# A change to a kernel

A Trainium2 kernel in Tile for eight cores. Each change is traced through the code before it is run; then its result is given, and at the end why.

## The inputs

From the reference program:

~~~python
D_MODEL = 2048
BATCH = 1
SEQ = 256
DEPTH = 1
GRID_W = 64
CTX_LEN = 256
D_CONV = 2048
CONV_WIDTH = 31
D_RNN = 2048
RNN_BLOCKS = 16
RNN_BW = D_RNN // RNN_BLOCKS
SHORT_CONV = 4
LRU_C = 8.0
EPS = 1e-6
SPLITS = [D_CONV, 2 * D_CONV, 3 * D_CONV, 3 * D_CONV + D_RNN, 3 * D_CONV + 2 * D_RNN,
          3 * D_CONV + 2 * D_RNN + D_MODEL]
D_IN = 3 * D_CONV + 2 * D_RNN + 2 * D_MODEL
RX0 = 3 * D_CONV
RX1 = RX0 + D_RNN
kernel_name = "hybrid_conformer_rglru_dit_block"
_drawn_inputs = setup_float32
def setup_float32(seed: int = 0) -> dict:
    key = jax.random.key(0)
    ks = jax.random.split(key, 24)
    f32 = jnp.float32
    nrm = lambda k, shape, s: jax.random.normal(k, shape, f32) * s
    a0 = jax.random.uniform(ks[20], (DEPTH, 2, D_RNN), f32, 0.9, 0.999)
    s0 = a0 ** (1.0 / LRU_C)
    return {
        "x": nrm(ks[0], (BATCH, SEQ, D_MODEL), 1.0),
        "c": nrm(ks[1], (BATCH, D_MODEL), 1.0),
        "ctx": nrm(ks[2], (BATCH, CTX_LEN, D_MODEL), 1.0),
        "c_ctx": nrm(ks[3], (D_MODEL,), 1.0),
        "w_ada": nrm(ks[4], (DEPTH, D_MODEL, 3 * D_MODEL), 0.5 * D_MODEL ** -0.5),
        "b_ada": nrm(ks[5], (DEPTH, 3 * D_MODEL), 0.01),
        "norm_g": 1.0 + nrm(ks[6], (DEPTH, D_MODEL), 0.05),
        "w_in": nrm(ks[7], (DEPTH, D_MODEL, D_IN), D_MODEL ** -0.5),
        "b_in": nrm(ks[8], (DEPTH, D_IN), 0.01),
        "conv_dw": nrm(ks[9], (DEPTH, CONV_WIDTH, D_CONV), CONV_WIDTH ** -0.5),
        "conv_dw_b": nrm(ks[10], (DEPTH, D_CONV), 0.01),
        "conv_ln_g": 1.0 + nrm(ks[11], (DEPTH, D_CONV), 0.05),
        "conv_ln_b": nrm(ks[12], (DEPTH, D_CONV), 0.01),
        "w_conv_out": nrm(ks[13], (DEPTH, D_CONV, D_MODEL), D_CONV ** -0.5),
        "rnn_conv": nrm(ks[14], (DEPTH, 2, SHORT_CONV, D_RNN), SHORT_CONV ** -0.5),
        "rnn_conv_b": nrm(ks[15], (DEPTH, 2, D_RNN), 0.01),
        "rnn_w_r": nrm(ks[16], (DEPTH, 2, RNN_BLOCKS, RNN_BW, RNN_BW), RNN_BW ** -0.5),
        "rnn_b_r": nrm(ks[17], (DEPTH, 2, D_RNN), 0.01),
        "rnn_w_i": nrm(ks[18], (DEPTH, 2, RNN_BLOCKS, RNN_BW, RNN_BW), RNN_BW ** -0.5),
        "rnn_b_i": nrm(ks[19], (DEPTH, 2, D_RNN), 0.01),
        "rnn_lam": jnp.log(s0) - jnp.log1p(-s0),
        "w_rnn_out": nrm(ks[21], (DEPTH, D_RNN, D_MODEL), D_RNN ** -0.5),
        "w_o": nrm(ks[22], (DEPTH, D_MODEL, D_MODEL), D_MODEL ** -0.5),
        "final_g": 1.0 + nrm(ks[23], (D_MODEL,), 0.05),
    }
def setup_float32(seed=0):
    import zlib
    import numpy as np
    out = dict(_drawn_inputs(seed))
    spreads = {}
    factors = {'b_ada': 4.516,
     'norm_g': 3.827,
     'b_in': 6.527,
     'conv_dw_b': 8.0,
     'conv_ln_g': 8.0,
     'conv_ln_b': 61.501,
     'rnn_conv_b': 7.09,
     'rnn_b_r': 64.0,
     'rnn_b_i': 51.813}
    for name, (base, spread) in spreads.items():
        noise = np.random.default_rng([zlib.crc32(name.encode()), seed]).standard_normal(out[name].shape)
        drawn = base * np.exp(spread * noise) if base else spread * noise
        out[name] = __import__('jax').numpy.asarray(drawn.astype(out[name].dtype))
    for name, factor in factors.items():
        out[name] = (out[name] * factor).astype(out[name].dtype)
    return out
def setup_inputs():
    return {k: jnp.asarray(v).astype(jnp.bfloat16) for k, v in setup_float32(0).items()}
~~~

## The kernel

This version passes the check below. Lines that stand in the diff are not repeated here, as marked.

~~~python
import math
import concourse.bass as bass
from concourse import mybir
from concourse.masks import make_identity
AX = ("core_a", "core_b", "hbm")
BF = mybir.dt.bfloat16
F32 = mybir.dt.float32
I32 = mybir.dt.int32
ACT = mybir.ActivationFunctionType
ALU = mybir.AluOpType
GROUPS = [list(range(8))]
# ... lines 12 to 17 stand in the diff
N_ROWS = 26
def input_shard_spec():
    return {
        "x": (None, None, AX),
        "ctx": (None, None, AX),
        "norm_g": (None, AX),
        "conv_dw": (None, None, AX),
        "conv_dw_b": (None, AX),
        "conv_ln_g": (None, AX),
        "conv_ln_b": (None, AX),
        "w_conv_out": (None, None, AX),
        "rnn_conv": (None, None, None, AX),
        "rnn_conv_b": (None, None, AX),
        "rnn_w_r": (None, None, AX, None, None),
        "rnn_b_r": (None, None, AX),
        "rnn_w_i": (None, None, AX, None, None),
        "rnn_b_i": (None, None, AX),
        "rnn_lam": (None, None, AX),
        "w_rnn_out": (None, None, AX),
        "w_o": (None, None, AX),
        "final_g": (AX,),
    }
def kernel(tc, ins, outs):
    nc = tc.nc
    out = outs[0]
    V, S, P, T = nc.vector, nc.scalar, nc.gpsimd, nc.tensor
    with (
        tc.sbuf_pool(name="sb", bufs=1) as sb,
        tc.sbuf_pool(name="wp", bufs=7) as wp,
        tc.psum_pool(name="pmm", bufs=6) as pmm,
        tc.psum_pool(name="psm", bufs=2) as psm,
        tc.manual_schedule(),
    ):
        def st(shape, dt, name):
            return sb.tile(shape, dt, name=name)
        def mm():
            return pmm.tile([128, 512], F32, name="mm")
        def small():
            return psm.tile([128, 512], F32, name="sm")
        ss_s, ss_r = st([128, 4], F32, "ss_s"), st([128, 8, 4], F32, "ss_r")
        xT = [st([128, 2, 256], BF, f"xT{i}") for i in range(2)]
        hn = [st([128, 8, 2, 258 - 2 * i], BF, f"hn{i}") for i in range(2)]
        g_s, g_r = st([128, 2, 2], F32, "g_s"), st([128, 8, 2, 2], F32, "g_r")
        h0_s, h0_r = st([128, 2, 2], F32, "sh_s"), st([128, 8, 2, 2], F32, "sh_r")
        ln_s, ln_r = st([128, 4], F32, "ln_s"), st([128, 8, 4], F32, "ln_r")
        v_s, v_r = st([128, 2, 256], BF, "v_s"), st([128, 8, 2, 256], BF, "v_r")
        h_s, h_r = st([128, 2, 256], BF, "h_s"), st([128, 8, 2, 256], BF, "h_r")
        y_s = [st([128, 2, 128], BF, f"y_s{i}") for i in range(2)]
        y_r = [st([128, 8, 2, 128], BF, f"y_r{i}") for i in range(2)]
        f_s = [st([128, 129], F32, f"f_s{i}") for i in range(2)]
        f_r = [st([128, 8, 129], F32, f"f_r{i}") for i in range(2)]
        recvs = [ss_r, hn[0], hn[1], g_r, h0_r, ln_r, v_r, h_r, y_r[0], y_r[1], f_r[0], f_r[1]]
        loads = []
        def hold(later, earlier, reason):
            tc.add_manual_dep(
                later.ins, earlier.ins.name,
                mybir.DependencyInfo(mybir.DependencyClass.Sync, mybir.DependencyReason.DATA), reason=reason)
        def load(dst, src, depth=None, after=None):
            d = nc.sync.dma_start(out=dst, in_=src)
            if depth and len(loads) >= depth:
                hold(d, loads[-depth], "keep the DMA queue short")
            if after is not None:
                hold(d, after, "leave the DMA queue to the send before")
            loads.append(d)
            return d
        pid = nc.sync.partition_id()
        col = pid * 256
        crow = st([32, 128], BF, "crow")
        xs = [st([128, 2, 256], BF, f"xs{i}") for i in range(2)]
        S.dma_start(out=xs[0][:], in_=ins["x"][0].rearrange("(t p) c -> p t c", p=128))
        S.dma_start(out=xs[1][:], in_=ins["ctx"][0].rearrange("(t p) c -> p t c", p=128))
        S.dma_start(out=crow[0:16, :], in_=ins["c"][0].rearrange("(k p) -> k p", p=128))
        wada_v = ins["w_ada"][0].rearrange("(k p) n -> p k n", p=128)
        win_v = ins["w_in"][0].rearrange("(k p) n -> p k n", p=128)
        wada, win = {}, {}
        def wtile():
            return wp.tile([128, 16, 256], BF, name="w")
        def load_cols(dst, view, off, parts, depth, after=None):
            n = 16 // parts
            for h in range(parts):
                src = view[:, h * n:(h + 1) * n, :] if off is None else view[:, h * n:(h + 1) * n, bass.ds(off, 256)]
                load(dst[:, h * n:(h + 1) * n, :], src, depth, after if h == 0 else None)
        def load_ada(seg, parts=4, depth=4, after=None):
            wada[seg] = wtile()
            load_cols(wada[seg], wada_v, col + seg * 2048, parts, depth, after)
        def load_win(seg, parts=4, depth=4, after=None):
            win[seg] = wtile()
            load_cols(win[seg], win_v, col + seg * 2048, parts, depth, after)
        erow = st([N_EARLY, 256], BF, "erow")
        prow = st([N_ROWS, 256], BF, "prow")
        def load_rows(*names):
            for nm in names:
                r, n = {"norm_g": (R_NG, 1), "conv_dw": (R_DW, 31), "conv_dw_b": (R_DWB, 1), "conv_ln_g": (R_LNG, 1),
                        "conv_ln_b": (R_LNB, 1), "rnn_conv": (R_RC, 8), "rnn_conv_b": (R_RCB, 2), "rnn_b_r": (R_BR, 2),
                        "rnn_b_i": (R_BI, 2), "rnn_lam": (R_LAM, 2), "b_in": (R_BIN, 7), "b_ada": (R_BADA, 3)}[nm]
                src = ins[nm]
                if nm == "rnn_conv":
                    src = src[0].rearrange("a b n -> (a b) n")
                elif nm in ("b_in", "b_ada"):
                    src = src[0].rearrange("(s n) -> s n", n=2048)[0:n, bass.ds(col, 256)]
# ... lines 118 to 124 stand in the diff
            if h == 0:
                nc.sync.dma_start(out=crow[16:32, :], in_=ins["c_ctx"][:].rearrange("(k p) -> k p", p=128))
            if h == 2:
                load_rows("b_ada")
        S.preload_act_table_set(SET_LN_EXP)
        ident = st([128, 128], BF, "ident")
        make_identity(nc, ident[:])
        load_rows("norm_g", "conv_dw")
        cst = st([128, 4], F32, "cst")
        V.memset(cst[:, 0:1], EPS)
        V.memset(cst[:, 1:2], 1.0 + 2.0 ** -23)
        V.memset(cst[:, 2:3], math.log(0.5))
        eps_c, one_c, lnh_c = cst[:, 0:1], cst[:, 1:2], cst[:, 2:3]
        vpad = st([128, 2, 4, 94], BF, "vpad")
        V.memset(vpad[:], 0.0)
        xpad = st([128, 2, 2, 262], BF, "xpad")
# ... lines 141 to 148 stand in the diff
            slot = iter(cc.sems)
            pending = []
            def gather(dst, src, pat, after=None, wait=True):
                sem = next(slot)
                if after is not None:
                    hold(nc.gpsimd.engine_nop(), after, "send behind this")
                inc = cc.remote_dma_broadcast_einops(dst[:], src[:], remote_sem=sem, repeat=pat)
                if wait:
                    cc.wait_inc(sem, inc, acquire=[dst[:]])
                else:
                    pending.append((sem, inc, dst))
            def await_(i):
                sem, inc, dst = pending[i]
                cc.wait_inc(sem, inc, acquire=[dst[:]])
            junk = st([128, 256], BF, "junk")
            junk2 = st([128, 256], BF, "junk2")
            for t in range(2):
                V.scalar_tensor_tensor(junk2[:], in0=xs[0][:, t, :], scalar=1.0, in1=xs[0][:, t, :], op0=ALU.mult,
                                       op1=ALU.mult, accum_out=ss_s[:, t:t + 1])
                S.activation(junk[:], xs[1][:, t, :], ACT.Square, accum_out=ss_s[:, 2 + t:3 + t])
            ps = small()
            psb = ps[:].bitcast(BF)
            for j in range(2):
                for t in range(2):
                    T.transpose(psb[:, j * 256 + t * 128:j * 256 + (t + 1) * 128],
                                xs[0][:, t, j * 128:(j + 1) * 128], ident[:])
            xt_done = V.tensor_copy(xT[0][:], psb[:, 0:512].rearrange("p (j f) -> p j f", j=2))
            gather(ss_r, ss_s, "R p f -> S p R f", wait=False)
            ps = small()
            psb = ps[:].bitcast(BF)
            T.transpose(psb[:, 0:32], crow[:], ident[0:32, 0:32])
            ce = st([128, 32], F32, "ce")
            S.activation(ce[:], psb[:, 0:32], ACT.Exp, scale=-1.0)
            V.tensor_scalar(ce[:], ce[:], 1.0, None, op0=ALU.add)
            cr = st([128, 32], F32, "cr")
            cr_done = V.reciprocal(cr[:], ce[:])
            gather(hn[0][:, :, :, 0:256], xT[0], "R p j f -> S p R j f", after=cr_done, wait=False)
# ... lines 186 to 192 stand in the diff
            ss_t = st([128, 4], F32, "ss_t")
            V.tensor_reduce(ss_t[:], ss_r[:].rearrange("p r s -> p s r"), axis=mybir.AxisListType.X, op=ALU.add)
            rstd = st([128, 4], F32, "rstd")
            S.activation(rstd[:], ss_t[:], ACT.Ln, bias=eps_c, scale=1.0 / 2048)
            S.activation(rstd[:], rstd[:], ACT.Exp, scale=-0.5)
            rdx = st([128, 256], BF, "rdx")
            for t in range(2):
                V.tensor_scalar(rdx[:, t * 128:(t + 1) * 128], ident[:], rstd[:, t:t + 1], None, op0=ALU.mult)
            psr = small()
            T.matmul(psr[:, 0:256], ones_b[:], rdx[:], start=True, stop=True)
            rsx = st([128, 256], BF, "rsx")
            V.tensor_copy(rsx[:], psr[:, 0:256])
            epar = st([128, 2, N_EARLY], F32, "epar")
            ps = small()
            psb = ps[:].bitcast(BF)
            for j in range(2):
                T.transpose(psb[:, j * 64:j * 64 + N_EARLY], erow[:, j * 128:(j + 1) * 128], ident[0:N_EARLY, 0:N_EARLY])
            V.tensor_copy(epar[:], psb[:, 0:128].rearrange("p (j r) -> p j r", j=2)[:, :, 0:N_EARLY])
            def epr(row, j):
                return epar[:, j, row:row + 1]
            ngs = st([128, 2, 1], F32, "ngs")
            V.tensor_scalar(ngs[:], epar[:, :, R_BADA + 1:R_BADA + 2], 1.0, None, op0=ALU.add)
            diag = [st([128, 31, 128], BF, f"diag{j}") for j in range(2)]
            def make_diag(j, lo, hi):
                for tap in range(lo, hi):
                    if j == 0:
                        S.activation(diag[j][:, tap, :], ident[:], ACT.Copy, scale=epr(R_DW + tap, j))
                    else:
# ... lines 221 to 234 stand in the diff
            xh = st([128, 2, 256], BF, "xh")
            ps = small()
            psb = ps[:].bitcast(BF)
            for t in range(2):
                V.tensor_scalar(xh[:, t, :], xs[1][:, t, :], rstd[:, 2 + t:3 + t], None, op0=ALU.mult)
            for j in range(2):
# ... lines 241 to 248 stand in the diff
            await_(1)
            gather(g_r, g_s, "R p j f -> S p R j f")
            def modulate(i, who, k0=0):
                res = []
                for k, e in enumerate(who, k0):
# ... lines 254 to 264 stand in the diff
                        res.append((V if e == "V" else P).tensor_scalar(t_, t_, g_, None, op0=ALU.mult))
                return res
            def shift(seg, po, nw):
                for j in range(2):
                    for k in range(16):
                        T.matmul(po[:, j * 2:j * 2 + nw], win[seg][:, k, j * 128:(j + 1) * 128], shb[:, k, 0:nw],
                                 start=k == 0, stop=k == 15)
            def bias(ps, seg, j, half=True):
                b = st([128, 1], F32, f"b{seg}{j}")
                if half:
                    V.tensor_scalar(b[:], ps, pr(R_BIN + seg, j), 0.5, op0=ALU.add, op1=ALU.mult)
                else:
                    V.tensor_scalar(b[:], ps, pr(R_BIN + seg, j), None, op0=ALU.add)
                return b[:]
            def proj(seg, i=0, interleave=False, n=257, ks=range(16), pss=None):
                pss = pss or [mm(), mm()]
                order = [(k, j) for k in ks for j in range(2)] if interleave else [
                    (k, j) for j in range(2) for k in range(16)]
                for k, j in order:
# ... lines 284 to 303 stand in the diff
            psb = ps[:].bitcast(BF)
            for j in range(2):
                T.transpose(psb[:, j * 64:j * 64 + N_ROWS], prow[:, j * 128:(j + 1) * 128], ident[0:N_ROWS, 0:N_ROWS])
            V.tensor_copy(par[:], psb[:, 0:128].rearrange("p (j r) -> p j r", j=2)[:, :, 0:N_ROWS])
            V.tensor_scalar(hpar[:], par[:], 0.5, None, op0=ALU.mult)
            def pr(row, j):
                return par[:, j, row:row + 1]
            def hp(row, j):
                return hpar[:, j, row:row + 1]
            lam = par[:, :, R_LAM:R_LAM + 2]
            sp1, sp2 = st([128, 2, 2], F32, "sp1"), st([128, 2, 2], F32, "sp2")
            kk = st([128, 2, 2], F32, "kk")
            V.scalar_tensor_tensor(sp1[:], in0=lam, scalar=-1.0, in1=lam, op0=ALU.mult, op1=ALU.max)
            S.activation(sp1[:], sp1[:], ACT.Exp, scale=-1.0)
# ... lines 318 to 336 stand in the diff
            load_win(SEG_ZC)
            load_win(SEG_ZR)
            load_win(SEG_GC)
            load_win(SEG_GR)
            wco = wtile()
            load_cols(wco, ins["w_conv_out"][0].rearrange("(k p) n -> p k n", p=128), None, 4, 4)
# ... lines 343 to 380 stand in the diff
            pg = proj(SEG_G)
            for j in range(2):
                tg = st([128, 256], BF, f"tg{j}")
# ... lines 384 to 393 stand in the diff
                    for dst, w, row in ((tr_t, wr, R_BR), (ti_t, wi, R_BI)):
                        ps = mm()
# ... lines 396 to 401 stand in the diff
            a1s = {}
            def decay_a(d, j):
                a1s[d, j] = st([128, 512], F32, f"a1{d}{j}")
                q = tr_t[d, j]
                S.activation(a1s[d, j][:], q[:], ACT.Exp, bias=kk[:, j, d:d + 1], scale=kk[:, j, d:d + 1])
                (V if d == 0 else P).tensor_tensor(q[:], a1s[d, j][:], a1s[d, j][:], op=ALU.mult)
            def decay_b(d, j):
                q = tr_t[d, j]
                S.activation(q[:], q[:], ACT.Ln, bias=one_c, scale=-1.0)
                S.activation(q[:], q[:], ACT.Exp, bias=lnh_c, scale=0.5)
            def scan(d, j):
                a1, h = a1s[d, j], bts[d, j]
                P.tensor_tensor(h[:], h[:], tr_t[d, j][:], op=ALU.mult)
                if d == 0:
                    V.tensor_tensor_scan(h[:], a1[:], h[:], 0.0, op0=ALU.mult, op1=ALU.add)
                else:
                    V.tensor_tensor_scan(h[:, 0:256][:, ::-1], a1[:, 0:256][:, ::-1], h[:, 0:256][:, ::-1], 0.0,
                                         op0=ALU.mult, op1=ALU.add)
# ... lines 420 to 438 stand in the diff
                    sl = vc[:, j, t * 128:(t + 1) * 128]
                    T.matmul(ps[:, 0:128], sl, sl, start=j == 0, stop=j == 1)
                for j in range(2):
                    T.matmul(ps[:, 128:129], vc[:, j, t * 128:(t + 1) * 128], ones_b[:, 0:1], start=j == 0, stop=j == 1)
                V.tensor_copy(ln_s[:, 2 * t:2 * t + 1], ps[:, 128:129])
                jk = st([128, 128], BF, f"jk{t}")
# ... lines 445 to 452 stand in the diff
            load_cols(wro, ins["w_rnn_out"][0].rearrange("(k p) n -> p k n", p=128), None, 4, 4, tot_done)
            wo = wtile()
            load_cols(wo, ins["w_o"][0].rearrange("(k p) n -> p k n", p=128), None, 4, 4)
            tv = tot[:].rearrange("p (t s) -> p s t", s=2)
            mr = st([128, 2, 2], F32, "mr")
            m2 = st([128, 2], F32, "m2")
            var = st([128, 2], F32, "var")
            V.tensor_scalar(mr[:, 0, :], tv[:, 0, :], 1.0 / 2048, None, op0=ALU.mult)
# ... lines 461 to 489 stand in the diff
            szr = [st([128, 256], BF, f"szr{j}") for j in range(2)]
            for j in range(2):
                S.activation(szr[j][:], pzr[j][:, 0:256], ACT.Silu, bias=bias(pzr[j][:, 256:257], SEG_ZR, j, False))
            for j in range(2):
                hs = st([128, 256], F32, f"hs{j}")
                P.tensor_tensor(hs[:], bts[0, j][:, 256:512], bts[1, j][:, 256:512], op=ALU.add)
                V.tensor_tensor(h_s[:, j, :], hs[:], szr[j][:], op=ALU.mult)
            gather(h_r, h_s, "R p j f -> S p R j f")
            pgc = proj(SEG_GC)
            tcg = [st([128, 256], BF, f"tcg{j}") for j in range(2)]
# ... lines 500 to 509 stand in the diff
                    T.matmul(psg[:, j:j + 1], wada[2][:, k, j * 128:(j + 1) * 128], cT[:, k, 0:1], start=k == 0, stop=k == 15)
            gtp, gtd, gtw = st([128, 2], F32, "gtp"), st([128, 256], BF, "gtd"), st([128, 256], BF, "gtw")
            for j in range(2):
# ... lines 513 to 518 stand in the diff
            for h in range(4):
                wv = wo[:, h * 4:(h + 1) * 4, :]
                V.tensor_tensor(wv, wv, gtw[:].unsqueeze(1).to_broadcast([128, 4, 256]), op=ALU.mult)
            y1 = [st([128, 256], F32, f"y1{j}") for j in range(2)]
            for j in range(2):
                ps = mm()
                for k in range(16):
                    T.matmul(ps[:, 0:256], wco[:, k, j * 128:(j + 1) * 128], v_r[:, k // 2, k % 2, :], start=k == 0, stop=k == 15)
                V.scalar_tensor_tensor(y1[j][:], in0=tcg[j][:], scalar=1.0, in1=ps[:, 0:256], op0=ALU.add, op1=ALU.mult)
            for t in range(2):
                ts_ = slice(t * 128, (t + 1) * 128)
                for j in range(2):
                    ps = mm()
                    for k in range(16):
                        T.matmul(ps[:, 0:128], wro[:, k, j * 128:(j + 1) * 128], h_r[:, k // 2, k % 2, ts_], start=k == 0, stop=k == 15)
                    y2 = st([128, 128], F32, f"y2{t}{j}")
                    V.scalar_tensor_tensor(y2[:], in0=trg[j][:, ts_], scalar=1.0, in1=ps[:, 0:128], op0=ALU.add, op1=ALU.mult)
                    V.tensor_tensor(y_s[t][:, j, :], y2[:], y1[j][:, ts_], op=ALU.add)
                gather(y_r[t], y_s[t], "R p j f -> S p R j f")
            for t in range(2):
                ps = mm()
                T.matmul(ps[:, 0:256], ident[:], xs[0][:, t, :], start=True, stop=False)
                for k in range(16):
                    T.matmul(ps[:, 0:256], y_r[t][:, k // 2, k % 2, :], wo[:, k, :], start=False, stop=k == 15)
                jn = st([128, 256], BF, f"jn{t}")
                S.activation(jn[:], ps[:, 0:256], ACT.Square, accum_out=f_s[t][:, 128:129])
                V.tensor_tensor(f_s[t][:, 0:128].bitcast(BF), ps[:, 0:256], fgb[:], op=ALU.mult)
                gather(f_r[t], f_s[t], "R p f -> S p R f")
            for t in range(2):
                fs = st([128, 1], F32, f"fs{t}")
                V.tensor_reduce(fs[:], f_r[t][:, :, 128:129].rearrange("p r s -> p s r"),
                                axis=mybir.AxisListType.X, op=ALU.add)
                rs = st([128, 1], F32, f"rs{t}")
                S.activation(rs[:], fs[:], ACT.Ln, bias=eps_c, scale=1.0 / 2048)
                S.activation(rs[:], rs[:], ACT.Exp, scale=-0.5)
                ov = out[0, t * 128:(t + 1) * 128, :].rearrange("p (r f) -> p r f", r=8)
                fv = f_r[t][:, :, 0:128].bitcast(BF)
                V.tensor_scalar(fv[:, 0:5, :], fv[:, 0:5, :], rs[:], None, op0=ALU.mult)
                S.activation(fv[:, 5:8, :], fv[:, 5:8, :], ACT.Copy, scale=rs[:])
                nc.sync.dma_start(out=ov, in_=fv)
~~~

## The check

Each version is built for the chip and then run in the instruction-level simulator with its race detector on. The run must end, and the outputs must be finite and agree with the reference within bounds. A version can fail by a data race, a semaphore race, a deadlock, NaN or inf, wrong values, a read of memory that it has not written, or a refusal by the build. The simulator fills memory that was never written with NaN and refuses most reads of bytes that still belong to an earlier tile. Tile gives a tile its slot at its first write; tiles of one tag take their slots in the order in which the code first writes them, while other ready work may be reordered; a deadlock over slots is found when the kernel is built.

## Change 1, to the kernel above

~~~diff
--- before.py
+++ after.py
@@ -12,6 +12,7 @@
 EPS = 1e-6
 SET_LN_EXP, SET_SILU = "natural_log_exp_and_others", "silu_and_others"
 SEG_A, SEG_G, SEG_ZC, SEG_XR, SEG_ZR, SEG_GC, SEG_GR = range(7)
+VT = 7
 R_DW, R_NG, R_BADA = 0, 31, 32
 N_EARLY = 35
 R_DWB, R_LNG, R_LNB, R_RC, R_RCB, R_BR, R_BI, R_LAM, R_BIN = 0, 1, 2, 3, 11, 13, 15, 17, 19
@@ -118,7 +119,7 @@
                 else:
                     src = src[0] if len(src.shape) == 3 else src[:, :]
                 tab = erow if nm in ("norm_g", "conv_dw", "b_ada") else prow
-                (nc.sync if nm in ("b_in", "b_ada") else P).dma_start(out=tab[r:r + n, :], in_=src)
+                (P if nm in ("norm_g", "conv_dw", "conv_ln_g", "conv_ln_b") else nc.sync).dma_start(out=tab[r:r + n, :], in_=src)
         wada[1] = wtile()
         for h in range(4):
             load(wada[1][:, h * 4:(h + 1) * 4, :], wada_v[:, h * 4:(h + 1) * 4, bass.ds(col + 2048, 256)])
@@ -141,8 +142,6 @@
         V.memset(xpad[:], 0.0)
         ones_b = st([128, 128], BF, "ones_b")
         V.memset(ones_b[:], 1.0)
-        ones_f = st([128, 128], F32, "ones_f")
-        V.memset(ones_f[:], 1.0)
         ident_f = st([128, 128], F32, "ident_f")
         V.tensor_copy(ident_f[:], ident[:])
         with tc.collective(replica_groups=GROUPS, shared_outs=[r[:] for r in recvs], sems=12) as cc:
@@ -186,7 +185,8 @@
             await_(0)
             win[SEG_XR] = wtile()
             load(win[SEG_XR][:, 0:4, :], win_v[:, 0:4, bass.ds(col + SEG_XR * 2048, 256)], None, xt_done)
-            load_rows("rnn_conv", "rnn_conv_b")
+            load_rows("conv_ln_g", "conv_ln_b")
+            load_rows("b_in", "rnn_conv", "rnn_conv_b", "rnn_lam", "rnn_b_r", "rnn_b_i")
             cT = st([128, 16, 2], BF, "cT")
             V.tensor_tensor(cT[:].rearrange("p k w -> p w k"), psb[:, 0:32].rearrange("p (w k) -> p w k", w=2),
                             cr[:].rearrange("p (w k) -> p w k", w=2), op=ALU.mult)
@@ -221,14 +221,17 @@
                         P.tensor_scalar(diag[j][:, tap, :], ident[:], epr(R_DW + tap, j), None, op0=ALU.mult)
             psa = small()
             def ada(seg):
-                for j in range(2):
-                    o = (seg * 2 + j) * 2
-                    for k in range(16):
+                for k in range(16):
+                    for j in range(2):
+                        o = (seg * 2 + j) * 2
                         m = T.matmul(psa[:, o:o + 2], wada[seg][:, k, j * 128:(j + 1) * 128], cT[:, k, :],
-                                     start=k == 0, stop=k == 15)
+                                     start=k == 0 and j == 0, stop=k == 15 and j == 1)
                 return m
-            make_diag(0, 0, 8)
+            make_diag(0, VT, VT + 6)
             ada_done = ada(1)
+            warm = mm()
+            for _ in range(4):
+                T.matmul(warm[:, 0:256], ident[:], rdx[:], start=True, stop=True)
             for j in range(2):
                 g_done = V.tensor_scalar(g_s[:, j, :], psa[:, (2 + j) * 2:(2 + j) * 2 + 2], ngs[:, j, :], epr(R_NG, j),
                                          op0=ALU.add, op1=ALU.mult)
@@ -241,8 +244,9 @@
                 for t in range(2):
                     T.transpose(psb[:, j * 256 + t * 128:j * 256 + (t + 1) * 128],
                                 xh[:, t, j * 128:(j + 1) * 128], ident[:])
-            V.tensor_copy(xT[1][:], psb[:, 0:512].rearrange("p (j f) -> p j f", j=2))
-            load_rows("b_in")
+            S.copy(xT[1][:], psb[:, 0:512].rearrange("p (j f) -> p j f", j=2))
+            for _ in range(3):
+                T.matmul(warm[:, 0:256], ident[:], rdx[:], start=True, stop=True)
             for h in range(1, 4):
                 load(win[SEG_XR][:, h * 4:(h + 1) * 4, :],
                      win_v[:, h * 4:(h + 1) * 4, bass.ds(col + SEG_XR * 2048, 256)], None, ada_done if h == 1 else None)
@@ -254,11 +258,14 @@
                     r, j = k // 2, k % 2
                     t_ = hn[i][:, r, j, 0:256]
                     g_ = g_r[:, r, j, i:i + 1]
-                    if e == "A":
+                    if e in "MQ":
+                        if e == "M":
+                            S.activation(t_, t_, ACT.Copy, scale=g_)
+                        else:
+                            P.tensor_scalar(t_, t_, g_, None, op0=ALU.mult)
+                        res.append(V.tensor_tensor(t_, t_, rsx[:], op=ALU.mult))
+                    elif e == "A":
                         res.append(S.activation(t_, t_, ACT.Copy, scale=g_))
-                    elif e == "M":
-                        S.activation(t_, t_, ACT.Copy, scale=g_)
-                        res.append(V.tensor_tensor(t_, t_, rsx[:], op=ALU.mult))
                     elif e == "N":
                         res.append(V.scalar_tensor_tensor(t_, in0=t_, scalar=g_, in1=rsx[:], op0=ALU.mult, op1=ALU.mult))
                     else:
@@ -284,20 +291,15 @@
                     T.matmul(pss[j][:, 0:n], win[seg][:, k, j * 128:(j + 1) * 128], hn[i][:, k // 2, k % 2, 0:n],
                              start=k == 0, stop=k == 15)
                 return pss
-            mod0 = modulate(0, "NNMNMNMN")
-            mod0 += modulate(0, "MNMNMNMN", 8)
+            mod0 = modulate(0, "NNMMQMMQMMQMQMQM")
             gather(hn[1], xT[1], "R p j f -> S p R j f", after=mod0[1], wait=False)
-            load_rows("rnn_lam", "rnn_b_r", "rnn_b_i", "conv_dw_b", "conv_ln_g", "conv_ln_b")
+            load_rows("conv_dw_b")
             load_ada(0, after=mod0[5])
             load_win(SEG_A)
-            wr = st([128, 4, 128], BF, "wr")
-            wi = st([128, 4, 128], BF, "wi")
-            load(wr[:], ins["rnn_w_r"][0].rearrange("d b i j -> i (d b) j"), 4)
-            load(wi[:], ins["rnn_w_i"][0].rearrange("d b i j -> i (d b) j"), 4)
-            make_diag(0, 8, 12)
             pxr = [proj(SEG_XR, 0, True, 256)]
+            for j in range(2):
+                S.copy(xpad[:, j, 1, 3:259], pxr[0][j][:, 0:256])
             await_(2)
-            modulate(1, "VVAVVAVVAVVAVVAV")
             par = st([128, 2, N_ROWS], F32, "par")
             hpar = st([128, 2, N_ROWS], F32, "hpar")
             ps = small()
@@ -318,19 +320,59 @@
             V.tensor_scalar(sp2[:], lam, -1.0, 0.0, op0=ALU.mult, op1=ALU.max)
             V.tensor_scalar(sp1[:], sp1[:], 1.0, None, op0=ALU.add)
             S.activation(sp1[:], sp1[:], ACT.Ln)
+            modulate(1, "VVAVVAVVAVVAVVAV")
             V.tensor_tensor(sp1[:], sp1[:], sp2[:], op=ALU.add)
             V.tensor_scalar(kk[:], sp1[:], -4.0, None, op0=ALU.mult)
+            kp = st([128, 2, 2, 4], F32, "kp")
+            for d, slots, taps in ((0, (2, 1, 0, 3), (0, 1, 2, 3)), (1, (0, 1, 2, 3), (3, 2, 1, 0))):
+                for n, (s_, tap) in enumerate(zip(slots, taps)):
+                    k_ = par[:, :, R_RC + d * 4 + tap:R_RC + d * 4 + tap + 1]
+                    if n == 0:
+                        V.tensor_copy(kp[:, :, d, s_:s_ + 1], k_)
+                    else:
+                        V.tensor_tensor(kp[:, :, d, s_:s_ + 1], kp[:, :, d, slots[n - 1]:slots[n - 1] + 1], k_, op=ALU.add)
             pxr.append(proj(SEG_XR, 1, True, 256))
-            make_diag(0, 12, 31)
+            for j in range(2):
+                S.copy(xpad[:, j, 0, 3:259], pxr[1][j][:, 0:256])
+            make_diag(0, VT + 6, 31)
             S.preload_act_table_set(SET_SILU)
-            make_diag(1, 0, 7)
+            make_diag(1, VT, VT + 5)
+            xc, acc = {}, {}
+            for d in range(2):
+                for j in range(2):
+                    acc[d, j] = st([128, 2, 256], F32, f"xca{d}{j}")
+                    xc[d, j] = st([128, 2, 256], BF, f"xc{d}{j}")
+            def short_conv(d, i, taps):
+                for tap in taps:
+                    for j in range(2):
+                        src = xpad[:, j, 1 - i, 3 * d + tap:3 * d + tap + 256]
+                        kc = pr(R_RC + d * 4 + tap, j)
+                        ac = acc[d, j][:, 1 - i, :]
+                        if tap == 0:
+                            V.tensor_scalar(ac, src, kc, None, op0=ALU.mult)
+                        else:
+                            V.scalar_tensor_tensor(ac, in0=src, scalar=kc, in1=ac, op0=ALU.mult, op1=ALU.add)
+            def short_fix(d, i):
+                lo = 0 if d == 0 else 253
+                for j in range(2):
+                    edge = acc[d, j][:, 1 - i, lo:lo + 3]
+                    V.scalar_tensor_tensor(edge, in0=kp[:, j, d, 0:3], scalar=nbx[:, j, i:i + 1], in1=edge,
+                                           op0=ALU.mult, op1=ALU.add)
+                for j in range(2):
+                    S.activation(xc[d, j][:, 1 - i, :], acc[d, j][:, 1 - i, :], ACT.Identity, bias=cb[:, j, d, i:i + 1])
+            short_conv(0, 0, range(4))
             ada(0)
             for j in range(2):
                 sh_done = V.tensor_scalar(h0_s[:, j, :], psa[:, j * 2:j * 2 + 2], epr(R_BADA, j), None, op0=ALU.add)
             gather(h0_r, h0_s, "R p j f -> S p R j f", wait=False)
             load_win(SEG_G, after=sh_done)
             await_(3)
-            make_diag(1, 7, 31)
+            wr = st([128, 4, 128], BF, "wr")
+            wi = st([128, 4, 128], BF, "wi")
+            load(wr[:], ins["rnn_w_r"][0].rearrange("d b i j -> i (d b) j"), 4)
+            load(wi[:], ins["rnn_w_i"][0].rearrange("d b i j -> i (d b) j"), 4)
+            make_diag(1, VT + 5, 31)
+            short_conv(1, 0, range(2))
             shb = st([128, 16, 2], BF, "shb")
             V.tensor_copy(shb[:], h0_r[:].rearrange("p r j f -> p (r j) f"))
             V.tensor_copy(hn[0][:, :, :, 256:257].rearrange("p r j f -> p (r j) f"), shb[:, :, 0:1])
@@ -343,38 +385,29 @@
             load_ada(2)
             fgb = st([128, 256], BF, "fgb")
             load(fgb[:], ins["final_g"][:].unsqueeze(0).to_broadcast([128, 256]), 4)
-            xc = {}
-            acc = {}
-            for d in range(2):
-                for j in range(2):
-                    acc[d, j] = st([128, 2, 256], F32, f"xca{d}{j}")
-                    xc[d, j] = st([128, 2, 256], BF, f"xc{d}{j}")
-            def short_conv(d, sl):
-                n = sl.stop - sl.start
-                for tap in range(4):
-                    for j in range(2):
-                        src = xpad[:, j, sl, 3 * d + tap:3 * d + tap + 256]
-                        kc = pr(R_RC + d * 4 + tap, j)
-                        ac = acc[d, j][:, sl, :]
-                        if tap == 0:
-                            V.tensor_scalar(ac, src, kc, pr(R_RCB + d, j), op0=ALU.mult, op1=ALU.add)
-                        else:
-                            V.scalar_tensor_tensor(xc[d, j][:, sl, :] if tap == 3 else ac, in0=src, scalar=kc, in1=ac,
-                                                   op0=ALU.mult, op1=ALU.add)
             pa = proj(SEG_A, 0, True, 256, range(8))
             psx = small()
             shift(SEG_XR, psx[:, 0:4], 2)
-            bx = st([128, 2, 2], F32, "bx")
+            short_conv(1, 0, range(2, 4))
+            bx, nbx = st([128, 2, 2], F32, "bx"), st([128, 2, 2], F32, "nbx")
+            cb = st([128, 2, 2, 2], F32, "cb")
             for j in range(2):
                 V.tensor_scalar(bx[:, j, :], psx[:, j * 2:j * 2 + 2], pr(R_BIN + SEG_XR, j), None, op0=ALU.add)
-            for i in range(2):
-                for j in range(2):
-                    S.activation(xpad[:, j, 1 - i, 3:259], pxr[i][j][:, 0:256], ACT.Identity, bias=bx[:, j, i:i + 1])
-            proj(SEG_A, 0, True, 256, range(8, 16), pa)
-            psx = small()
-            shift(SEG_A, psx[:, 4:8], 1)
-            ba = [bias(psx[:, 4 + 2 * j:5 + 2 * j], SEG_A, j) for j in range(2)]
-            short_conv(0, slice(0, 2))
+            V.tensor_scalar(nbx[:], bx[:], -1.0, None, op0=ALU.mult)
+            for j in range(2):
+                for d in range(2):
+                    V.tensor_scalar(cb[:, j, d, :], bx[:, j, :], kp[:, j, d, 3:4], pr(R_RCB + d, j), op0=ALU.mult, op1=ALU.add)
+            for d in range(2):
+                short_fix(d, 0)
+            for j in range(2):
+                for k in range(8):
+                    T.matmul(pa[j][:, 256:257], win[SEG_A][:, k, j * 128:(j + 1) * 128], shb[:, k, 0:1], start=False,
+                             stop=False)
+            proj(SEG_A, 0, True, 257, range(8, 16), pa)
+            for d in range(2):
+                short_conv(d, 1, range(4))
+                short_fix(d, 1)
+            ba = [bias(pa[j][:, 256:257], SEG_A, j) for j in range(2)]
             ua = [st([128, 256], BF, f"ua{j}") for j in range(2)]
             for j in range(2):
                 S.activation(ua[j][:], pa[j][:, 0:256], ACT.Identity, bias=ba[j], scale=0.5)
@@ -384,10 +417,6 @@
                 S.activation(tg[:], pg[j][:, 0:256], ACT.Tanh, bias=bias(pg[j][:, 256:257], SEG_G, j), scale=0.5)
                 V.scalar_tensor_tensor(vpad[:, j, :, 15:79], in0=tg[:].rearrange("p (a b) -> p a b", a=4), scalar=1.0,
                                        in1=ua[j][:].rearrange("p (a b) -> p a b", a=4), op0=ALU.add, op1=ALU.mult)
-            pz = proj(SEG_ZC)
-            szc = [st([128, 256], BF, f"szc{j}") for j in range(2)]
-            for j in range(2):
-                S.activation(szc[j][:], pz[j][:, 0:256], ACT.Silu, bias=bias(pz[j][:, 256:257], SEG_ZC, j, False))
             tr_t, ti_t, bts = {}, {}, {}
             def gates(d):
                 for j in range(2):
@@ -396,6 +425,8 @@
                         T.matmul(ps[:], w[:, d * 2 + j, :], xc[d, j][:].rearrange("p a b -> p (a b)"), start=True, stop=True)
                         dst[d, j] = st([128, 512], BF if dst is ti_t else F32, f"t{row}{d}{j}")
                         S.activation(dst[d, j][:], ps[:], ACT.Tanh, bias=hp(row + d, j), scale=0.5)
+            def gate_inputs(d):
+                for j in range(2):
                     bts[d, j] = st([128, 512], F32, f"bt{d}{j}")
                     V.scalar_tensor_tensor(bts[d, j][:], in0=ti_t[d, j][:], scalar=1.0,
                                            in1=xc[d, j][:].rearrange("p a b -> p (a b)"), op0=ALU.add, op1=ALU.mult)
@@ -420,19 +451,39 @@
                     V.tensor_tensor_scan(h[:, 256:512][:, ::-1], a1[:, 256:512][:, ::-1], h[:, 256:512][:, ::-1],
                                          h[:, 0:1], op0=ALU.mult, op1=ALU.add)
             vc = st([128, 2, 256], BF, "vc")
+            dacc = [st([128, 4, 64], F32, f"dacc{j}") for j in range(2)]
+            def dwconv_dve(j):
+                for tap in range(VT):
+                    src = vpad[:, j, :, tap:tap + 64]
+                    if tap == 0:
+                        V.tensor_scalar(dacc[j][:], src, epr(R_DW, j), pr(R_DWB, j), op0=ALU.mult, op1=ALU.add)
+                    else:
+                        V.scalar_tensor_tensor(dacc[j][:], in0=src, scalar=epr(R_DW + tap, j), in1=dacc[j][:],
+                                               op0=ALU.mult, op1=ALU.add)
             def dwconv(j):
                 ps = mm()
-                for tap in range(31):
-                    T.matmul(ps[:, 0:256], diag[j][:, tap, :], vpad[:, j, :, tap:tap + 64], start=tap == 0, stop=tap == 30)
-                S.activation(vc[:, j, :], ps[:, 0:256], ACT.Identity, bias=pr(R_DWB, j))
+                for tap in range(VT, 31):
+                    T.matmul(ps[:, 0:256], diag[j][:, tap, :], vpad[:, j, :, tap:tap + 64], start=tap == VT, stop=tap == 30)
+                V.tensor_tensor(vc[:, j, :], ps[:, 0:256], dacc[j][:].rearrange("p a b -> p (a b)"), op=ALU.add)
             gates(0)
-            dwconv(0)
-            short_conv(1, slice(0, 2))
             gates(1)
+            pz = proj(SEG_ZC)
+            for j in range(2):
+                dwconv_dve(j)
+            gate_inputs(0)
             S.preload_act_table_set(SET_LN_EXP)
-            dwconv(1)
             decay_a(0, 0)
             decay_a(0, 1)
+            gate_inputs(1)
+            dwconv(0)
+            decay_a(1, 0)
+            decay_a(1, 1)
+            decay_b(0, 0)
+            decay_b(0, 1)
+            scan(0, 0)
+            dwconv(1)
+            decay_b(1, 0)
+            decay_b(1, 1)
             for t in range(2):
                 ps = small()
                 for j in range(2):
@@ -445,8 +496,6 @@
                 V.scalar_tensor_tensor(jk[:], in0=ps[:, 0:128], scalar=1.0, in1=ident_f[:], op0=ALU.mult, op1=ALU.mult,
                                        accum_out=ln_s[:, 2 * t + 1:2 * t + 2])
             gather(ln_r, ln_s, "R p f -> S p R f")
-            decay_a(1, 0)
-            decay_a(1, 1)
             tot = st([128, 4], F32, "tot")
             tot_done = V.tensor_reduce(tot[:], ln_r[:].rearrange("p r s -> p s r"), axis=mybir.AxisListType.X, op=ALU.add)
             wro = wtile()
@@ -461,29 +510,33 @@
             V.tensor_tensor(m2[:], mr[:, 0, :], mr[:, 0, :], op=ALU.mult)
             V.scalar_tensor_tensor(var[:], in0=tv[:, 1, :], scalar=1.0 / 2048, in1=m2[:], op0=ALU.mult, op1=ALU.subtract)
             V.tensor_scalar(var[:], var[:], 0.0, None, op0=ALU.max)
-            decay_b(0, 0)
             S.activation(var[:], var[:], ACT.Ln, bias=eps_c)
             S.activation(mr[:, 1, :], var[:], ACT.Exp, scale=-0.5)
-            rb = st([128, 4, 128], F32, "rb")
-            for q in range(4):
-                V.tensor_scalar(rb[:, q, :], ident_f[:], mr[:, q // 2, q % 2:q % 2 + 1], None, op0=ALU.mult)
+            mrh, mrl = st([128, 4], BF, "mrh"), st([128, 4], BF, "mrl")
+            mrv = mr[:].rearrange("p s t -> p (s t)")
+            V.tensor_copy(mrh[:], mrv)
+            V.tensor_tensor(mrl[:], mrv, mrh[:], op=ALU.subtract)
+            rb = [st([128, 4, 128], BF, f"rb{i}") for i in range(2)]
+            for b_, m_ in zip(rb, (mrh, mrl)):
+                V.tensor_tensor(b_[:], ident[:].unsqueeze(1).to_broadcast([128, 4, 128]),
+                                m_[:].unsqueeze(2).to_broadcast([128, 4, 128]), op=ALU.mult)
             pzr = proj(SEG_ZR)
-            scan(0, 0)
-            decay_b(0, 1)
-            decay_b(1, 0)
-            decay_b(1, 1)
+            S.preload_act_table_set(SET_SILU)
+            szc = [st([128, 256], BF, f"szc{j}") for j in range(2)]
+            for j in range(2):
+                S.activation(szc[j][:], pz[j][:, 0:256], ACT.Silu, bias=bias(pz[j][:, 256:257], SEG_ZC, j, False))
             psb_ln = small()
-            T.matmul(psb_ln[:], ones_f[:], rb[:].rearrange("p a b -> p (a b)"), start=True, stop=True)
+            for i_, b_ in enumerate(rb):
+                T.matmul(psb_ln[:], ones_b[:], b_[:].rearrange("p a b -> p (a b)"), start=i_ == 0, stop=i_ == 1)
             dv = st([128, 2, 256], F32, "dv")
             for j in range(2):
                 V.tensor_tensor(dv[:, j, :], vc[:, j, :], psb_ln[:, 0:256], op=ALU.subtract)
                 V.tensor_tensor(dv[:, j, :], dv[:, j, :], psb_ln[:, 256:512], op=ALU.mult)
-            scan(0, 1)
-            S.preload_act_table_set(SET_SILU)
             for j in range(2):
                 sv_ = st([128, 256], BF, f"sv{j}")
                 S.activation(sv_[:], dv[:, j, :], ACT.Silu, bias=pr(R_LNB, j), scale=pr(R_LNG, j))
                 V.tensor_tensor(v_s[:, j, :], sv_[:], szc[j][:], op=ALU.mult)
+            scan(0, 1)
             scan(1, 0)
             scan(1, 1)
             gather(v_r, v_s, "R p j f -> S p R j f")
@@ -500,10 +553,6 @@
             trg = [st([128, 256], BF, f"trg{j}") for j in range(2)]
             for j in range(2):
                 S.activation(tcg[j][:], pgc[j][:, 0:256], ACT.Tanh, bias=bias(pgc[j][:, 256:257], SEG_GC, j), scale=0.5)
-            pgr = proj(SEG_GR)
-            for j in range(2):
-                S.activation(trg[j][:], pgr[j][:, 0:256], ACT.Tanh, bias=bias(pgr[j][:, 256:257], SEG_GR, j), scale=0.5)
-            S.preload_act_table_set(SET_LN_EXP)
             psg = small()
             for j in range(2):
                 for k in range(16):
@@ -513,6 +562,10 @@
                 V.tensor_scalar(gtp[:, j:j + 1], psg[:, j:j + 1], epr(R_BADA + 2, j), 0.5, op0=ALU.add, op1=ALU.mult)
             for j in range(2):
                 V.tensor_scalar(gtd[:, j * 128:(j + 1) * 128], ident[:], gtp[:, j:j + 1], None, op0=ALU.mult)
+            pgr = proj(SEG_GR)
+            for j in range(2):
+                S.activation(trg[j][:], pgr[j][:, 0:256], ACT.Tanh, bias=bias(pgr[j][:, 256:257], SEG_GR, j), scale=0.5)
+            S.preload_act_table_set(SET_LN_EXP)
             psg = small()
             T.matmul(psg[:, 0:256], ones_b[:], gtd[:], start=True, stop=True)
             V.tensor_copy(gtw[:], psg[:, 0:256])
~~~

### Trace

1. Hunks in order.
 - `VT = 7` is added. `load_rows` sends norm_g, conv_dw and conv_ln_* from gpsimd and the rest from sync. `ones_f` goes.
 - Row loads are regrouped. `ada` is k-outer with one start per bank. `make_diag` covers taps 7..30.
 - `warm` is a new "mm" tile. `xT[1]` is copied by ScalarE. `modulate` gains "Q".
 - `xpad` is filled without bias. `kp`, `nbx` and `cb` are new. `short_conv` is split by segment and tap, and `short_fix` is new.
 - `wr`/`wi` load later. The SEG_A shift goes into column 256 of `pa`.
 - `dacc` takes seven depthwise taps on VectorE. The gate, decay and scan order changes. LayerNorm broadcasts through `rb` hi/lo in bf16. The `psg` block moves ahead of `pgr`.

2. Rows. Are all 26 rows of `prow` written before `T.transpose(..., prow[...])`? The calls give conv_ln_g, conv_ln_b (rows 1, 2), b_in (19-25), rnn_conv (3-10), rnn_conv_b (11-12), rnn_lam (17-18), rnn_b_r (13-14), rnn_b_i (15-16), and later conv_dw_b (row 0). That makes 26, all traced before the transposes. `erow` still gets norm_g, conv_dw and b_ada. The `col` value comes from `nc.sync.partition_id()`, and b_in and b_ada are the only row loads using it; both are on sync.

3. `ada`. Does one start for two interleaved groups lose a sum? For seg=1: k=0, j=0 writes columns 4:6 with start; k=0, j=1 writes 6:8 without; k=1 then adds to both. The Trainium skill states that a first_mm clears the written-bits of the whole 2 KiB bank on the quadrants it touches. So the j=1 write overwrites, and later ones add. The old form also gave correct sums. `ada(0)` clears the bank's bits again, but `g_s` was already computed from columns 4:8, and bits are not data. `psa` is a full bank.

4. `warm` and the mm slots (6). First writes: warm 1, pxr[0] 2-3, pxr[1] 4-5, pa 6-7, pg 8-9, gates 10-17, pz 18-19, dwconv 20-21, pzr 22-23, pgc 24-25, pgr 26-27. Tile 7 needs warm, whose last access is a matmul issued far earlier. Tiles 8-9 need pxr[0], released by `S.copy(xpad...)`. With pz, both dwconv tiles and pzr, exactly six can be live; pzr takes slots drained by the tanh of `gates(1)`. Tiles 24-25 need pz or dwconv slots, freed by `szc` and `vc`, neither of which waits on pgc. No cycle. `rdx` and `ident` are written before the first warm matmul.

5. `small` (2 slots). `psa` holds one until `sh_done`; the xh tile and the par tile pass through the other. `psx` follows `sh_done`, and the second `psx` is gone. The two LN tiles, `psb_ln` and the `psg` tiles are each drained by VectorE operations that do not depend on a later small tile.

6. `modulate(0, "NNMMQMMQMMQMQMQM")`: 16 letters, so k=0..15, with `mod0[1]` and `mod0[5]` existing. At k=4, "Q" runs `P.tensor_scalar(t_, t_, g_...)`, all in SBUF, then VectorE multiplies by `rsx`. GpSimd reaches the nop before the hn[1] send after k=14; its work needs only `g_r` and hn[0], so the send is delayed but not blocked. Pending indices stay 0 ss, 1 hn0, 2 hn1, 3 h0. `await_(2)` still precedes `modulate(1, ...)`, which now follows par.

7. Bias moved out of the short convolution. Is zero padding kept right? Formerly x+b was convolved with zeros outside. For d=0, output t reads position t+tap-3: t=0 misses taps 0,1,2, t=1 misses 0,1, t=2 misses 0. The slots (2,1,0,3) with taps (0,1,2,3) give kp[2]=k0, kp[1]=k0+k1, kp[0]=k0+k1+k2, kp[3]=all. The edge `lo=0` subtracts b·kp[0:3], matching. For d=1, t=253 misses tap 3, 254 misses 2,3, 255 misses 1,2,3; kp[0]=k3, kp[1]=k3+k2, kp[2]=k3+k2+k1, and `lo = 253` matches. `cb` is b·kp[3] plus `R_RCB + d`.

8. Segments: pxr[0] goes to `xpad[:, j, 1, ...]`, pxr[1] to index 0, and `acc[...][:, 1 - i, :]` agrees with the old `1 - i` and `bx[:, j, i]`. Taps 0-1 then 2-3 for (1,0), all four elsewhere, each starting with the tap 0 write. The largest slice is 6:262 of 262. `short_fix` writes every half of all four `xc` tiles before `gates`. Scalars are F32 [128,1] pairs.

9. `pa` column 256. k=0..7 on 0:256 with start at k=0 clears that bank's bits; the eight `shb` matmuls then overwrite once and add seven times; `proj(..., 257, range(8, 16), pa)` adds k=8..15 with start false. It reads `hn[0][..., 256]`, filled by `V.tensor_copy(hn[0][:, :, :, 256:257]...)` from `shb[:, :, 0:1]`, the same r, j order. All 16 terms appear once. The V read of column 256 precedes the S read through `ba[j]`, so the bank is not shared at once.

10. Depthwise. `diag[0]` gets 7..12 then 13..30, `diag[1]` 7..11 then 12..30. `dwconv` reads 7..30 and starts at tap 7. `dacc` covers 0..6 plus the bias, and `vc` adds both: one PSUM input, legal. The bias once added by ScalarE is gone, so it counts once.

11. Order of gates. `bts` comes from `gate_inputs(d)` before `scan(d, j)`; every scan follows its `decay_b`. Could engines wait in a ring? S: exps (0,·), (1,·), then decay_b. V: squares for d=0, gate_inputs(1), `vc` 0. P: squares for d=1, then the product of `scan(0, 0)`, which needs decay_b(0,0), which needs only V's square. Acyclic. Ln/Exp runs under SET_LN_EXP; `szc` and `sv_` follow `S.preload_act_table_set(SET_SILU)`.

12. LN broadcast. `mrv` flattens to mean t0, mean t1, rstd t0, rstd t1, the old q order. `mrh` plus `mrl` keeps about 16 bits, two matmuls accumulate into one bank, and all operands are bf16. `ones_f` has no remaining reader.

13. Weight slots (7). GC, GR, wco and ada2 are tiles 8-11 and reuse wada[1], XR, wada[0] and A, all finished by the end of `pa`. wro and wo reuse G and ZC. The earlier `psg` needs ada2 only. `wr`/`wi` load before `gates(0)`. SBUF grows by about 1.6 KiB net: `dacc` 2048 added, `ones_f` 512 removed, `rb` equal.

14. Weighing. No fault followed to an end. The riskiest new accesses are the start-less writes in `ada` and to `pa` column 256, closed by `start=k == 0 and j == 0` and by the start at k=0 of `pa`, both clearing the whole bank. The edge algebra of `kp` checks on both sides. The forecast is that the version passes.

Verdict before the run: it passes the check (chance of passing: 84 in 100).

### Result

The version passed the check.

## Why change 1 passed

A near version deadlocked:

~~~text
concourse.bass_interp.DeadlockException: Deadlock detected!
Tile sm_275 (needed by I-278, InstMatmult from kernel.py::245) is waiting for a slot of tag 'sm' (without tag= or offset=, a tile's tag is its name) of pool 'psm' (bufs=2); all of that tag's slots are held by sm_228, sm_267.
If the tiles on a line above must be live at the same time, raise bufs= for their tag or give some of them another tag.
Core 0, ins I-279, InstMatmult from kernel.py::245 deadlocked waiting for instruction I-278, InstMatmult from kernel.py::245 to start in instruction I-279
[cut]
~~~

From that version to this one:

~~~diff
--- before.py
+++ after.py
@@ -226,9 +226,9 @@
                         o = (seg * 2 + j) * 2
                         m = T.matmul(psa[:, o:o + 2], wada[seg][:, k, j * 128:(j + 1) * 128], cT[:, k, :],
-                                     start=k == 0, stop=k == 15)
+                                     start=k == 0 and j == 0, stop=k == 15 and j == 1)
                 return m
             make_diag(0, VT, VT + 6)
             ada_done = ada(1)
-            warm = small()
+            warm = mm()
             for _ in range(4):
                 T.matmul(warm[:, 0:256], ident[:], rdx[:], start=True, stop=True)
@@ -402,5 +402,5 @@
             for j in range(2):
                 for k in range(8):
-                    T.matmul(pa[j][:, 256:257], win[SEG_A][:, k, j * 128:(j + 1) * 128], shb[:, k, 0:1], start=k == 0,
+                    T.matmul(pa[j][:, 256:257], win[SEG_A][:, k, j * 128:(j + 1) * 128], shb[:, k, 0:1], start=False,
                              stop=False)
             proj(SEG_A, 0, True, 257, range(8, 16), pa)
~~~

The change could most easily have broken in the two-slot pool `psm`. `psa = small()` stays live from `ada(1)` until `sh_done` reads it after `ada(0)`. Only one "sm" slot is left, and the transposes of `xh` need it.

The near version wrote `warm = small()`, and the passing one writes `warm = mm()`. In the near version `warm` takes the second slot with its first four matmuls. Its last three stand in the code after the `xh` transposes and `S.copy(xT[1][:], ...)`, so it cannot be released before them. The transposes wait for a slot that only later work frees. The message fits: sm_275, wanted by an InstMatmult, waits while sm_228 and sm_267 hold both slots. The message gives no variable names, but its line 245 is the `T.transpose` of `xh` (the second line of the hunk that begins at new line 244, and the near version has the same line numbers there). Tiles of one tag are first written in code order, so the two holders are the "sm" tiles written just before it, `psa` and `warm`, both with uses still to come. The rule (a tag's slots, all held) comes from the message.

In the passing version `warm` is the first of six "mm" slots and its matmuls finish early.

The same hunk also moves `start` in `ada` to `k == 0 and j == 0`. By the Trainium skill, a start clears the bits of the whole bank, so a start for each j would drop the k=0 product of j=0. The near version deadlocked first, so that is not run.

On a chip. No chip run of this version is shown, and a pass in the simulator leaves that open.

The trace in hindsight. Steps 4 and 5 decided it: `warm` counted as an "mm" tile, and "the xh tile and the par tile pass through the other" slot beside `psa`. Step 14, though, ranks the start-less writes as riskiest, while the run of the near version shows the slot of `warm` as the failure actually met. Recounted: 26 rows of `prow`, 16 letters in `modulate`, 27 "mm" tiles up to `pgr` (eight more follow, for `y1`, `y2` and the output), 13 weight tiles, taps 7 to 30 on TensorE and 0 to 6 on VectorE. Step 12's "no remaining reader" of `ones_f` holds in the printed code, since every line range marked in the kernel stands in the diff and the one reader, the old `psb_ln` matmul, is replaced there. The pass settles, by the build, the slot cycles of steps 4, 5 and 13 and, for the simulator, the engine order of step 11.

To carry over. When a scratch PSUM tile with both early and late uses is added, count the tiles of its tag that are live between its first write and its last use, including any older accumulator still unread, against `bufs`. When accumulation groups in one bank, on the same quadrants, are interleaved, check that one start serves them all (or, on trn2, a memset to 0 and no start).
